# A change to a kernel

A Trainium2 kernel in Tile for eight cores. Each change is traced through the code before it is run; then its result is given, and at the end why.

## The inputs

From the reference program:

~~~python
D_MODEL = 1024
BATCH = 1
SEQ = 1024
DEPTH = 1
CHUNK = 64
N_MIXERS = 3
RMS_EPS = 1e-6
POOL_WINDOWS = (2, 4, 8, 16)
POOL_GROUPS = 4
POOL_GROUP_DIM = D_MODEL // POOL_GROUPS
GDN_HEADS = 8
GDN_HEAD_DIM = D_MODEL // GDN_HEADS
GDN_CONV = 4
FOX_HEADS = 8
FOX_HEAD_DIM = D_MODEL // FOX_HEADS
FOX_BLOCK = 128
MOE_GROUPS = 4
MOE_EXPERTS_PER_GROUP = 4
MOE_EXPERTS = MOE_GROUPS * MOE_EXPERTS_PER_GROUP
MOE_TOP_K = 2
MOE_D_FF = D_MODEL // 2
kernel_name = "hybrid_pool_gdn_fox_hmoe"
~~~

The reference program's inputs, by name, type and shape, before any split over the cores:

~~~text
x: bfloat16 [1, 1024, 1024]
norm_mix_g: bfloat16 [1, 1024]
norm_ffn_g: bfloat16 [1, 1024]
pool_w_in: bfloat16 [1, 1024, 1024]
pool_w_grp: bfloat16 [1, 4, 256, 256]
pool_scale: bfloat16 [1, 1024]
gdn_w_in: bfloat16 [0, 1024, 4112]
gdn_conv_w: bfloat16 [0, 4, 3072]
gdn_a_log: bfloat16 [0, 8]
gdn_dt_bias: bfloat16 [0, 8]
gdn_norm_g: bfloat16 [0, 128]
gdn_w_out: bfloat16 [0, 1024, 1024]
fox_w_in: bfloat16 [0, 1024, 4104]
fox_b_f: bfloat16 [0, 8]
fox_q_norm_g: bfloat16 [0, 128]
fox_k_norm_g: bfloat16 [0, 128]
fox_w_out: bfloat16 [0, 1024, 1024]
moe_w_group: bfloat16 [1, 1024, 4]
moe_b_group: bfloat16 [1, 4]
moe_w_router: bfloat16 [1, 1024, 16]
moe_b_router: bfloat16 [1, 16]
moe_w_gate: bfloat16 [1, 16, 1024, 512]
moe_w_up: bfloat16 [1, 16, 1024, 512]
moe_w_down: bfloat16 [1, 16, 512, 1024]
~~~

## The kernel

This version passes the check below.

~~~python
import ml_dtypes
import numpy as np
from contextlib import ExitStack
import concourse.bass as bass
import concourse.tile as tile
from concourse import mybir
from concourse.masks import make_identity
from concourse.replica_groups import CoreAddress, get_dma_mask_from_physical, logical_to_physical_core_id
F32 = mybir.dt.float32
BF16 = mybir.dt.bfloat16
U32 = mybir.dt.uint32
I32 = mybir.dt.int32
ACT = mybir.ActivationFunctionType
ALU = mybir.AluOpType
AX = mybir.AxisListType
ENG = mybir.EngineType
CAP = 32
QCOL = ((0, 256), (256, 512), (512, 768), (768, 1024))
NQ = len(QCOL)
EPS = 1e-6
WINDOWS = (2, 4, 8, 16)
def input_shard_spec():
    ax = ("core_a", "core_b", "hbm")
    return {
        "moe_w_gate": (None, ax, None, None),
        "moe_w_up": (None, ax, None, None),
        "moe_w_down": (None, ax, None, None),
    }
BW = 128 + 16 + 16
def pool_tables():
    t = np.zeros((2, 128, 4, BW), np.float64)
    for v in range(2):
        for g, w in enumerate(WINDOWS):
            for i in range(128):
                n = min(i + 1, w) if v == 0 else w
                for r in range(max(0, i - w + 1), i + 1):
                    t[v, r, g, i] += 1.0 / n
                t[v, i, g, i] -= 1.0
            if v:
                for row in range(128):
                    for i in range(16):
                        if row % 16 - 16 > i - w:
                            t[v, row, g, 128 + i] = 1.0 / w
    b = t.astype(ml_dtypes.bfloat16)
    b[:, :, :, 144:160] = (t[:, :, :, 0:16] - b[:, :, :, 0:16].astype(np.float64)).astype(ml_dtypes.bfloat16)
    return b.reshape(2, 128, 4 * BW)
def kernel(tc, ins, outs):
    nc = tc.nc
    V, S, G, T, SP = nc.vector, nc.scalar, nc.gpsimd, nc.tensor, nc.sync
    x, out = ins["x"], outs[0]
    out2 = out[0] if len(out.shape) == 3 else out
    with ExitStack() as es:
        cst = es.enter_context(tc.sbuf_pool(name="cst", bufs=1))
        wrk = es.enter_context(tc.sbuf_pool(name="wrk", bufs=2))
        psp = es.enter_context(tc.psum_pool(name="psp", bufs=3))
        psx = es.enter_context(tc.psum_pool(name="psx", bufs=1))
        def sb(shape, dt, name):
            return cst.tile(shape, dt, name=name)
        def ps(shape, dt=F32):
            return psp.tile(shape, dt, name="ps", tag="ps")
        pas = [psx.tile([128, 2, 8, CAP], F32, name=f"pa{i}") for i in range(2)]
        prb = psx.tile([128, 512], F32, name="pr")
        pr = prb[:, 0:20]
        pcs = [psx.tile([128, 512], F32, name=f"pc{i}") for i in range(2)]
        es.enter_context(tc.manual_schedule())
        xs = sb([128, 1024], BF16, "xs")
        xh = sb([16, 1024], BF16, "xh")
        win = [sb([128, 8, 256], BF16, f"win{g}") for g in range(4)]
        wgrp = sb([128, 4, 2, 256], BF16, "wgrp")
        win_v = ins["pool_w_in"][0].rearrange("(p k) c -> p k c", k=8)
        bt = sb([128, 4, BW], BF16, "bt")
        bt_d = nc.inline_tensor(pool_tables(), name="pool_tab")
        g1u = sb([128, 8], BF16, "g1u")
        scb = sb([128, 1024], BF16, "scb")
        srow = sb([1, 1024], BF16, "srow")
        wown = sb([128, 1024], BF16, "wown")
        wq = sb([128, 256], BF16, "wq")
        vec = sb([128, 2, 8], BF16, "vec")
        wra = sb([128, 8, 4], BF16, "wra")
        wrb = sb([128, 8, 16], BF16, "wrb")
        bias = sb([128, 20], BF16, "bias")
        wg = [sb([128, 8, 512], BF16, f"wg{j}") for j in range(2)]
        wu = [sb([128, 8, 512], BF16, f"wu{j}") for j in range(2)]
        wd = [sb([128, 4, 1024], BF16, f"wd{j}") for j in range(2)]
        def load_win(g, k0=0, k1=8, eng=SP):
            return eng.dma_start(out=win[g][:, k0:k1], in_=win_v[:, k0:k1, g * 256:(g + 1) * 256])
        def load_up(t, nm, j, eng, g0=0, g1=4):
            return eng.dma_start(out=t[:].rearrange("p (g e) c -> p g (e c)", g=4)[:, g0:g1],
                                 in_=ins[nm][0, j].rearrange("(g p e) c -> p g (e c)", g=4, p=128)[:, g0:g1])
        def load_dn(j, eng):
            return eng.dma_start(out=wd[j][:], in_=ins["moe_w_down"][0, j].rearrange("(f p) c -> p f c", p=128))
        gpe = "(g p e) -> p g e"
        S.dma_start(out=g1u[:], in_=ins["norm_mix_g"][0].rearrange("(p k) -> p k", k=8))
        S.dma_start(out=vec[:, 0].rearrange("p (g e) -> p g e", g=4), in_=ins["norm_ffn_g"][0].rearrange(gpe, g=4, p=128))
        S.dma_start(out=vec[:, 1].rearrange("p (g e) -> p g e", g=4), in_=ins["pool_scale"][0].rearrange(gpe, g=4, p=128))
        pid = SP.partition_id()
        SP.dma_start(out=xs[:], in_=x[0, bass.ds(pid * 128, 128), :])
        SP.dma_start(out=xh[:], in_=x[0, bass.ds(((pid + 7) % 8) * 128 + 112, 16), :])
        SP.dma_start(out=wq[:], in_=ins["pool_w_grp"][0].rearrange("g (p e) c -> g e p c", e=2)[
            bass.ds(pid // 2, 1), bass.ds(pid % 2, 1)].rearrange("g e p c -> (g e p) c"))
        load_win(3, 0, 4)
        load_win(3, 4, 8)
        load_win(1)
        SP.dma_start(out=wown[:], in_=ins["pool_w_in"][0].rearrange("(p k) c -> k p c", k=8)[bass.ds(pid, 1)].rearrange("k p c -> (k p) c"))
        SP.dma_start(out=bt[:].rearrange("p g c -> p (g c)"), in_=bt_d[bass.ds((pid + 7) // 8, 1)].rearrange("v p c -> (v p) c"))
        def hold(dmas, name, reason):
            for d in dmas:
                tc.add_manual_dep(d.ins, name, mybir.DependencyInfo(
                    mybir.DependencyClass.Sync, mybir.DependencyReason.DATA), reason=reason)
        onesb = sb([128, 128], BF16, "onesb")
        V.memset(onesb[:], 1.0)
        wtile = sb([128, 512], BF16, "wtile")
        V.memset(wtile[:], 0.0)
        epst = sb([128, 1], F32, "epst")
        V.memset(epst[:], EPS)
        onef = sb([16, 128], F32, "onef")
        V.memset(onef[:], 1.0)
        for t in pas:
            V.memset(t[:], 0.0)
        warm = sb([128, 2], F32, "warm")
        S.activation(out=warm[:, 0:1], in_=epst[:], func=ACT.Sqrt)
        def dummy(n, bank=None):
            for _ in range(n):
                pw = ps([128, 512])[:] if bank is None else bank[:].rearrange("p i r c -> p (i r c)")
                T.matmul(pw, lhsT=wtile[:, 0:128], rhs=wtile[:], start=True, stop=True)
        dummy(7)
        idb = sb([128, 128], BF16, "idb")
        G.affine_select(out=idb[:], in_=onesb[:], pattern=[[1, 128]], compare_op=ALU.is_equal,
                        fill=0.0, base=0, channel_multiplier=-1)
        rep = sb([16, 8, 16], F32, "rep")
        G.affine_select(out=rep[:], in_=onef[:].rearrange("p (a b) -> p a b", a=8), pattern=[[0, 8], [1, 16]],
                        compare_op=ALU.is_equal, fill=0.0, base=0, channel_multiplier=-1)
        G.dma_start(out=wrb[:].rearrange("p (g e) c -> p g (e c)", g=4), in_=ins["moe_w_router"][0].rearrange("(g p e) c -> p g (e c)", g=4, p=128))
        G.dma_start(out=wra[:].rearrange("p (g e) c -> p g (e c)", g=4), in_=ins["moe_w_group"][0].rearrange("(g p e) c -> p g (e c)", g=4, p=128))
        G.dma_start(out=srow[:], in_=ins["pool_scale"][:, :])
        gpid = nc.gpsimd.partition_id()
        G.dma_start(out=bias[:, 0:4], in_=ins["moe_b_group"][0:1, :].broadcast_to([128, 4]))
        G.dma_start(out=bias[:, 4:20], in_=ins["moe_b_router"][0:1, :].broadcast_to([128, 16]))
        upt = sb([128, 128], BF16, "upt")
        G.affine_select(out=upt[:], in_=onesb[:], pattern=[[1, 128]], compare_op=ALU.is_gt,
                        fill=0.0, base=0, channel_multiplier=-1)
        io16 = sb([128, 16], F32, "io16")
        G.iota(io16[:], pattern=[[1, 16]], base=0, channel_multiplier=0, allow_small_or_imprecise_dtypes=True)
        iosl = sb([128, CAP], BF16, "iosl")
        G.iota(iosl[:], pattern=[[1, CAP]], base=-128, channel_multiplier=0, allow_small_or_imprecise_dtypes=True)
        L8 = sb([128, 8], F32, "L8")
        V.memset(L8[:], -3.0e38)
        xr = [sb([128, 8, 8, CAP], BF16, f"xr{j}") for j in range(2)]
        yr0 = [sb([128, 2, 512], BF16, f"yr0{b}") for b in range(2)]
        yr1 = [sb([128, 2, c1 - c0], BF16, f"yr1{q}") for q, (c0, c1) in enumerate(QCOL)]
        og = [sb([128, 8, c1 - c0], BF16, f"og{q}") for q, (c0, c1) in enumerate(QCOL)]
        cr = sb([16, 8, 2], F32, "cr")
        vr = sb([128, 8, 80], BF16, "vr")
        qr = sb([128, 4, 2, 2, 20], BF16, "qr")
        ca = sb([16, 8, 16], F32, "ca")
        g1f = sb([128, 8], F32, "g1f")
        V.tensor_copy(g1f[:], g1u[:])
        pm = [ps([128, 4, 128], BF16) for _ in range(2)]
        for k in range(8):
            T.transpose(pm[k // 4][:, k % 4, :], xs[:, k::8], idb[:])
        ph = ps([128, 8, 16], BF16)
        for k in range(8):
            T.transpose(ph[:, k, :], xh[:, k::8], idb[0:16, 0:16])
        wqT = sb([128, 2, 128], BF16, "wqT")
        def q_tr():
            pt = pcs[0][:, 0:128].bitcast(BF16).rearrange("p (e c) -> p e c", e=2)
            for et in range(2):
                T.transpose(pt[:, et], wq[:, et::2], idb[:])
            S.copy(wqT[:], pt)
        ss = sb([128, 2], F32, "ss")
        junk = sb([128, 1024], BF16, "junk")
        S.activation(out=junk[:], in_=xs[:], func=ACT.Square, accum_out=ss[:, 0:1])
        q_tr()
        xhi = [sb([128, 4, 128], BF16, f"xhi{i}") for i in range(2)]
        xlo = [sb([128, 4, 128], BF16, f"xlo{i}") for i in range(2)]
        xgh = sb([128, 8, 16], F32, "xgh")
        xhl = sb([128, 8, 32], BF16, "xhl")
        rs1 = sb([128, 2], F32, "rs1")
        xg = sb([128, 4, 128], F32, "xg")
        g1b = [g1f[:, 4 * i:4 * i + 4].unsqueeze(2).broadcast_to([128, 4, 128]) for i in range(2)]
        V.tensor_tensor(out=xhi[0][:], in0=pm[0][:], in1=g1b[0], op=ALU.mult)
        V.tensor_tensor(out=xg[:], in0=pm[1][:], in1=g1b[1], op=ALU.mult)
        V.tensor_tensor(out=xgh[:], in0=ph[:], in1=g1f[:].unsqueeze(2).broadcast_to([128, 8, 16]), op=ALU.mult)
        S.copy(xhi[1][:], xg[:])
        S.copy(xhl[:, :, 0:16], xgh[:])
        V.tensor_tensor(out=xhl[:, :, 16:32], in0=xgh[:], in1=xhl[:, :, 0:16], op=ALU.subtract)
        S.activation(out=rs1[:, 0:1], in_=ss[:, 0:1], func=ACT.Sqrt, bias=epst[:], scale=1.0 / 1024)
        V.reciprocal(out=rs1[:, 0:1], in_=rs1[:, 0:1])
        S.activation(out=junk[0:16], in_=xh[:], func=ACT.Square, accum_out=ss[0:16, 1:2])
        prs = prb[:, 300:301]
        xT = sb([128, 8, 128], BF16, "xT")
        def rstd_halo():
            T.matmul(prs, lhsT=rep[:].rearrange("p a b -> p (a b)"), rhs=ss[0:16, 1:2], start=True, stop=True)
            S.activation(out=rs1[:, 1:2], in_=prs, func=ACT.Sqrt, bias=epst[:], scale=1.0 / 1024)
            V.reciprocal(out=rs1[:, 1:2], in_=rs1[:, 1:2])
        def scale_rows():
            for b in range(2):
                T.matmul(pcs[b][:], lhsT=onesb[0:1, :], rhs=srow[:, b * 512:(b + 1) * 512], start=True, stop=True)
            S.copy(scb[:, 0:512], pcs[0][:])
            V.tensor_copy(scb[:, 512:1024], pcs[1][:])
        def x_lo(k0, k1):
            for k in range(k0, k1):
                V.scalar_tensor_tensor(out=xlo[0][:, k], in0=pm[0][:, k], scalar=g1f[:, k:k + 1], in1=xhi[0][:, k],
                                       op0=ALU.mult, op1=ALU.subtract)
            if k0 == 0:
                G.tensor_tensor(out=xlo[1][:], in0=xg[:], in1=xhi[1][:], op=ALU.subtract)
        uh = sb([128, 4, 256], BF16, "uh")
        ul = sb([128, 4, 256], BF16, "ul")
        hh = sb([128, 4, 256], BF16, "hh")
        hl = sb([128, 4, 256], BF16, "hl")
        zh = sb([128, 4, 2, 128], BF16, "zh")
        zl = sb([128, 4, 2, 128], BF16, "zl")
        ssq = sb([128, 4], F32, "ssq")
        wgs = sb([128, 4, 2, 256], BF16, "wgs")
        def u_mm(g):
            pu = pas[(3, 1, 2, 0).index(g) % 2][:].rearrange("p i r c -> p (i r c)")[:, 0:256]
            pv = ps([128, 256])[:] if g != 1 else prb[:, 0:256]
            def own():
                for k in range(8):
                    T.matmul(pu, lhsT=xhi[k // 4][:, k % 4], rhs=win[g][:, k], start=(k == 0), stop=(k == 7))
                    if g == 3 and k == 3:
                        q_mm()
                        x_tr()
            def halo():
                for s in range(2):
                    for j in range(4):
                        T.matmul(pv[32 * j:32 * j + 32], lhsT=xhl[:, 4 * s + j], rhs=win[g][:, 4 * s + j],
                                 start=(s == 0), stop=(s == 1))
            def ev(i, p, a, b):
                S.activation(out=a[:, g], in_=p, func=ACT.Copy, scale=rs1[:, i:i + 1])
                V.scalar_tensor_tensor(out=b[:, g], in0=p, scalar=rs1[:, i:i + 1], in1=a[:, g],
                                       op0=ALU.mult, op1=ALU.subtract)
            if g == 3:
                own()
                halo()
                ev(0, pu, uh, ul)
                yield
                rstd_halo()
                ev(1, pv, hh, hl)
            else:
                halo()
                own()
                ev(1, pv, hh, hl)
                ev(0, pu, uh, ul)
        def z_mm(g):
            pz = ps([128, 2, 128])
            for ct in range(2):
                T.matmul(pz[:, ct], lhsT=uh[:, g, ct::2], rhs=bt[:, g, 0:128], start=True, stop=False)
                T.matmul(pz[:, ct, 0:16], lhsT=hh[:, g, ct::2], rhs=bt[:, g, 128:144], start=False, stop=False)
                T.matmul(pz[:, ct, 0:16], lhsT=hl[:, g, ct::2], rhs=bt[:, g, 128:144], start=False, stop=False)
                if g:
                    T.matmul(pz[:, ct, 0:16], lhsT=uh[:, g, ct::2], rhs=bt[:, g, 144:160], start=False, stop=False)
                T.matmul(pz[:, ct], lhsT=ul[:, g, ct::2], rhs=bt[:, g, 0:128], start=False, stop=True)
            S.copy(zh[:, g], pz[:])
            V.tensor_tensor(out=zl[:, g], in0=pz[:], in1=zh[:, g], op=ALU.subtract)
        def y_mm(g):
            c = slice(g * 256, (g + 1) * 256)
            py = pcs[g // 2][:, g % 2 * 256:g % 2 * 256 + 256]
            T.matmul(py, lhsT=idb[:], rhs=xs[:, c], start=True, stop=False)
            for ct in range(2):
                T.matmul(py, lhsT=zh[:, g, ct, :], rhs=wgs[:, g, ct, :], start=False, stop=(ct == 1))
            for ct in range(2):
                T.matmul(pr, lhsT=zh[:, g, ct, :], rhs=qh[:, g, ct, :], start=False, stop=False)
                T.matmul(pr, lhsT=zh[:, g, ct, :], rhs=ql[:, g, ct, :], start=False, stop=False)
                T.matmul(pr, lhsT=zl[:, g, ct, :], rhs=qh[:, g, ct, :], start=False, stop=(g == 0 and ct == 1))
            S.activation(out=junk[:, c], in_=py, func=ACT.Square, accum_out=ssq[:, g:g + 1])
        vf = sb([128, 2, 8], F32, "vf")
        wf = sb([128, 8, 20], F32, "wf")
        whl = sb([128, 8, 2, 20], BF16, "whl")
        wh, wl = whl[:, :, 0, :], whl[:, :, 1, :]
        qf = sb([128, 2, 20], F32, "qf")
        qhl = sb([128, 2, 2, 20], BF16, "qhl")
        q32 = sb([128, 20], F32, "q32")
        qs = sb([128, 2, 20], BF16, "qs")
        qh, ql = qr[:, :, :, 0, :], qr[:, :, :, 1, :]
        def q_prep():
            k = bass.ds(gpid // 2 * 2, 2)
            G.tensor_copy(vf[:], vec[:])
            G.tensor_tensor(out=vf[:, 1, :], in0=vf[:, 0, :], in1=vf[:, 1, :], op=ALU.mult)
            vb = vf[:, 1, k].unsqueeze(2)
            G.tensor_tensor(out=qf[:, :, 0:4], in0=wra[:, k], in1=vb.broadcast_to([128, 2, 4]), op=ALU.mult)
            G.tensor_tensor(out=qf[:, :, 4:20], in0=wrb[:, k], in1=vb.broadcast_to([128, 2, 16]), op=ALU.mult)
            G.tensor_copy(qhl[:, :, 0], qf[:])
            G.tensor_tensor(out=qhl[:, :, 1], in0=qf[:], in1=qhl[:, :, 0], op=ALU.subtract)
        def q_mm():
            pq = pcs[1][:, 0:40]
            for et in range(2):
                T.matmul(pq, lhsT=wqT[:, et], rhs=qhl[:, et], start=(et == 0), stop=(et == 1))
            V.tensor_reduce(out=q32[:], in_=pq.rearrange("p (h n) -> p n h", h=2), axis=AX.X, op=ALU.add)
            V.tensor_copy(qs[:, 0], q32[:])
            d = V.tensor_tensor(out=qs[:, 1], in0=q32[:], in1=qs[:, 0], op=ALU.subtract)
            hold((SP.dma_start(out=wgrp[:], in_=ins["pool_w_grp"][0].rearrange("g (p e) c -> p g e c", e=2)), load_win(2), load_win(0)),
                 d.ins.name, "Q goes first")
        def q_send():
            cc.remote_dma_broadcast_einops(qr[:].rearrange("p g c h n -> p (g c) (h n)"), qs[:].rearrange("p h n -> p (h n)"),
                                           remote_sem=sems[SL + 2], repeat="R p f -> S p R f")
            cc.wait_inc(sems[SL + 2], 16, acquire=[qr[:]])
        def pool_prep():
            vb = vf[:, 0, :].unsqueeze(2)
            G.tensor_tensor(out=wf[:, :, 0:4], in0=wra[:], in1=vb.broadcast_to([128, 8, 4]), op=ALU.mult)
            G.tensor_tensor(out=wf[:, :, 4:20], in0=wrb[:], in1=vb.broadcast_to([128, 8, 16]), op=ALU.mult)
            G.tensor_copy(wh, wf[:])
            G.tensor_tensor(out=wl, in0=wf[:], in1=wh, op=ALU.subtract)
        def scale_w():
            for g in (3, 1, 2, 0):
                G.tensor_tensor(out=wgs[:, g], in0=wgrp[:, g],
                                in1=scb[:, g * 256:(g + 1) * 256].unsqueeze(1).broadcast_to([128, 2, 256]), op=ALU.mult)
        woT = sb([128, 4, 2, 128], BF16, "woT")
        vs = sb([128, 80], BF16, "vs")
        sv = sb([128, 4, 20], BF16, "sv")
        def v_tr():
            pt = pas[0][:].rearrange("p i r c -> p (i r c)").bitcast(BF16).rearrange("p (g e c) -> p g e c", g=4, e=2)
            for g in range(4):
                for ct in range(2):
                    T.transpose(pt[:, g, ct, :], wown[:, g * 256 + ct:(g + 1) * 256:2], idb[:])
            S.copy(woT[:], pt)
        def v_mm():
            pv = pas[0][:].rearrange("p i r c -> p (i r c)")[:, 0:80].rearrange("p (g c) -> p g c", g=4)
            for g in range(4):
                for ct in range(2):
                    T.matmul(pv[:, g, :], lhsT=woT[:, g, ct, :], rhs=qh[:, g, ct, :], start=(ct == 0), stop=(ct == 1))
            d = V.tensor_copy(vs[:].rearrange("p (g c) -> p g c", g=4), pv)
            cc.remote_dma_broadcast_einops(vr[:], vs[:], remote_sem=sems[5], repeat="R p f -> S p R f")
            cc.wait_inc(sems[5], 16, acquire=[vr[:]])
            hold((load_up(wg[0], "moe_w_gate", 0, SP), load_up(wu[0], "moe_w_up", 0, SP), load_up(wg[1], "moe_w_gate", 1, SP)),
                 d.ins.name, "V goes first")
        def x_lo_logits():
            pv = ps([128, 4, 20])
            for k in range(8):
                T.matmul(pv[:], lhsT=xlo[k // 4][:, k % 4], rhs=vr[:, k, :], start=(k == 0), stop=(k == 7))
            V.tensor_scalar(out=sv[:], in0=pv[:], scalar1=rs1[:, 0:1], scalar2=None, op0=ALU.mult)
        def pool_lo():
            for g in range(4):
                T.matmul(pr, lhsT=bt[:, g, 0:128], rhs=sv[:, g, :], start=False, stop=False)
        def x_tr():
            px = ps([128, 8, 128], BF16)
            for k in range(8):
                T.transpose(px[:, k, :], xs[:, k // 2 * 256 + k % 2:k // 2 * 256 + 256:2], idb[:])
            V.tensor_copy(xT[:], px[:])
        def prx():
            for k in range(8):
                T.matmul(pr, lhsT=xT[:, k], rhs=wh[:, k, :], start=(k == 0), stop=False)
                T.matmul(pr, lhsT=xT[:, k], rhs=wl[:, k, :], start=False, stop=False)
        ec = es.enter_context(ExitStack())
        cc = ec.enter_context(tc.collective(
            replica_groups=[list(range(8))],
            shared_outs=[t[:] for t in (*xr, *yr0, *yr1, *og, cr, ca, vr, qr)],
            sems=6 + 2 + NQ + 2 * NQ + 3))
        sems = cc.sems
        SB, SY, SG, SL = 6, 8, 8 + NQ, 8 + 3 * NQ
        q_prep()
        u3 = u_mm(3)
        next(u3)
        next(u3, None)
        pool_prep()
        q_send()
        scale_rows()
        scale_w()
        list(u_mm(1))
        v_tr()
        z_mm(3)
        x_lo(0, 2)
        prx()
        v_mm()
        z_mm(1)
        y_mm(3)
        list(u_mm(2))
        x_lo(2, 4)
        list(u_mm(0))
        y_mm(1)
        x_lo_logits()
        z_mm(2)
        z_mm(0)
        y_mm(2)
        pool_lo()
        y_mm(0)
        k1, k8, kc, ki = [T.alloc_register(f"k{v}") for v in (1, 8, CAP, 8 * CAP)]
        for r, v in ((k1, 1), (k8, 8), (kc, CAP), (ki, 8 * CAP)):
            T.reg_mov(r, v)
        st = sb([128, 16], F32, "st")
        V.reduce_sum(out=st[:, 0:1], in_=ssq[:, 1:4], axis=AX.X)
        V.tensor_scalar(out=st[:, 1:2], in0=st[:, 0:1], scalar1=1.0 / 1024, scalar2=EPS, op0=ALU.mult, op1=ALU.add)
        rms = sb([128, 1], F32, "rms")
        rs2 = sb([128, 1], F32, "rs2")
        S.activation(out=rms[:], in_=ssq[:, 0:1], func=ACT.Sqrt, bias=st[:, 1:2], scale=1.0 / 1024)
        dummy(7)
        V.scalar_tensor_tensor(out=L8[:, 0:4], in0=bias[:, 0:4], scalar=rms[:], in1=prb[:, 0:4], op0=ALU.mult, op1=ALU.add)
        L16 = sb([128, 16], F32, "L16")
        V.scalar_tensor_tensor(out=L16[:], in0=bias[:, 4:20], scalar=rms[:], in1=prb[:, 4:20], op0=ALU.mult, op1=ALU.add)
        V.reciprocal(out=rs2[:], in_=rms[:])
        hn = sb([128, 1024], BF16, "hn")
        for b in range(2):
            S.activation(out=hn[:, b * 512:(b + 1) * 512], in_=pcs[b][:], func=ACT.Copy, scale=rs2[:])
        gm = sb([128, 8], F32, "gm")
        gi = sb([128, 8], U32, "gi")
        V.max(out=gm[:], in_=L8[:])
        V.max_index(out=gi[:], in_max=gm[:], in_values=L8[:])
        ne = sb([128, 4], F32, "ne")
        V.tensor_tensor(out=ne[:], in0=gi[:, 0:1].broadcast_to([128, 4]), in1=io16[:, 0:4], op=ALU.not_equal)
        el = sb([128, 16], F32, "el")
        V.scalar_tensor_tensor(out=el[:].rearrange("p (a b) -> p a b", a=4), in0=ne[:].unsqueeze(2).broadcast_to([128, 4, 4]),
                               scalar=-1.0e30, in1=L16[:].rearrange("p (a b) -> p a b", a=4), op0=ALU.mult, op1=ALU.add)
        em = sb([128, 8], F32, "em")
        ei = sb([128, 8], U32, "ei")
        V.max(out=em[:], in_=el[:])
        V.max_index(out=ei[:], in_max=em[:], in_values=el[:])
        oh = sb([128, 2, 16], BF16, "oh")
        V.tensor_tensor(out=oh[:], in0=ei[:, 0:2].unsqueeze(2).broadcast_to([128, 2, 16]),
                        in1=io16[:].unsqueeze(1).broadcast_to([128, 2, 16]), op=ALU.is_equal)
        sel = sb([128, 16], BF16, "sel")
        V.tensor_tensor(out=sel[:], in0=oh[:, 0], in1=oh[:, 1], op=ALU.add)
        pp = ps([128, 32])
        for o, m in ((0, upt), (16, onesb)):
            for i in range(2):
                T.matmul(pp[:, o:o + 16], lhsT=m[:], rhs=oh[:, i], start=(i == 0), stop=(i == 1))
        posm = sb([128, 16], BF16, "posm")
        V.scalar_tensor_tensor(out=posm[:], in0=sel[:], scalar=-128.0, in1=pp[:, 0:16], op0=ALU.mult, op1=ALU.add)
        S1 = sb([128, 2, 8, CAP], BF16, "S1")
        pv = posm[:].rearrange("p (s j) -> p j s", j=2)
        for j in range(2):
            V.tensor_tensor(out=S1[:, j], in0=pv[:, j].unsqueeze(2).broadcast_to([128, 8, CAP]),
                            in1=iosl[:].unsqueeze(1).broadcast_to([128, 8, CAP]), op=ALU.is_equal)
        cs = sb([16, 8, 2], F32, "cs")
        V.tensor_scalar(out=cs[:].rearrange("p s j -> p (s j)"), in0=pp[0:16, 16:32], scalar1=float(CAP), scalar2=1.0,
                        op0=ALU.min, op1=ALU.max)
        cc.remote_dma_broadcast_einops(cr[:], cs[:], remote_sem=sems[4], rearrange="R p S f -> S p R f")
        ds_ = [sb([128, 8, 8, CAP], BF16, f"ds{j}") for j in range(2)]
        g2f = vf[:, 0, :]
        ci = sb([1, 4, 8], I32, "ci")
        one8 = sb([1, 8], F32, "one8")
        V.memset(one8[:], 1.0)
        V.memset(ci[:, 2:4], 0)
        def widths():
            cc.wait_inc(sems[4], 16, acquire=[cr[:]])
            for j in range(2):
                V.tensor_tensor_scan(out=ci[:, j], data0=one8[:], data1=cr[0:1, :, j], initial=0.0, op0=ALU.mult, op1=ALU.add)
            V.tensor_reduce(out=ci[:, 2:4, 7], in_=cr[0:1].rearrange("p r e -> p e r"), axis=AX.X, op=ALU.max)
        for j in range(2):
            for a in range(4):
                pd = pas[a // 2] if a % 2 else ps([128, 2, 8, CAP])
                for e in range(2):
                    T.matmul(pd[:, e], lhsT=hn[:, a * 256 + e:(a + 1) * 256:2], rhs=S1[:, j], start=True, stop=True)
                k = 2 * a
                if a % 2 == 0:
                    V.tensor_tensor(out=ds_[j][:, :, k:k + 2, :].rearrange("p s e c -> p e s c"), in0=pd[:],
                                    in1=g2f[:, k:k + 2].unsqueeze(2).unsqueeze(3).broadcast_to([128, 2, 8, CAP]), op=ALU.mult)
                    if j == 1 and a == 0:
                        widths()
                else:
                    for e in range(2):
                        ev = S.activation(out=ds_[j][:, :, k + e, :], in_=pd[:, e], func=ACT.Copy, scale=g2f[:, k + e:k + e + 1])
                if a % 2:
                    kk = slice(2 * a - 2, 2 * a + 2)
                    cc.remote_dma_broadcast_einops(xr[j][:, :, kk, :].rearrange("p r k c -> p r (k c)"),
                                                   ds_[j][:, :, kk, :].rearrange("p s k c -> p s (k c)"),
                                                   remote_sem=sems[a // 2 if j == 0 else 2], rearrange="R p S f -> S p R f")
            gate_ins = ev
        dummy(2)
        for a in range(2):
            cc.wait_inc(sems[a], 16, acquire=[xr[0][:, :, 4 * a:4 * a + 4, :]])
        cc.wait_inc(sems[2], 32, acquire=[xr[1][:]])
        cf = sb([16, 16], F32, "cf")
        V.tensor_copy(cf[:], pp[0:16, 16:32])
        cc.remote_dma_broadcast_einops(ca[:], cf[:], remote_sem=sems[3], repeat="R p f -> S p R f")
        cc.wait_inc(sems[3], 16, acquire=[ca[:]])
        h32 = sb([128, 1024], F32, "h32")
        for b in range(2):
            S.copy(h32[:, b * 512:(b + 1) * 512], pcs[b][:])
        spk, sin, sout = [[T.shape_register(3 * j + i) for j in range(2)] for i in range(3)]
        def set_widths():
            _, n = nc.values_load_multi_w_load_instructions(
                ci[:, :, 7], engines=[ENG.PE], min_val=1, max_val=8 * CAP,
                skip_runtime_bounds_check_because="counts clipped to 1..CAP and the sums of 8 of them")
            e = (k1, k1)
            for j in range(2):
                T.move_shape([spk[j], sin[j], sout[j]], [[(k1, n[j]), e, e, e], [(k1, n[2 + j]), (ki, k8), e, e],
                                                         [(k1, n[2 + j]), (kc, k8), e, e]])
        xc = [sb([128, 8, 8 * CAP], BF16, f"xc{j}") for j in range(2)]
        hc = [sb([128, 4, 8 * CAP], BF16, f"hc{j}") for j in range(2)]
        offs = []
        def load_offs(*engs):
            _, o = nc.values_load_multi_w_load_instructions(ci[:, 0:2, 0:7], engines=engs, min_val=0, max_val=7 * CAP,
                skip_runtime_bounds_check_because="sums of at most 7 counts, each clipped to 1..CAP")
            offs[:] = [[0, *o[7 * j:7 * j + 7]] for j in range(2)]
        def pack(j, eng):
            for r in range(8):
                eng.tensor_copy(xc[j][:, :, bass.ds(offs[j][r], CAP)], xr[j][:, r])
        set_widths()
        load_offs(ENG.DVE, ENG.Pool)
        pack(0, V)
        pack(1, G)
        hold((load_up(wu[1], "moe_w_up", 1, SP, 0, 2), load_up(wu[1], "moe_w_up", 1, SP, 2, 4), load_dn(0, SP), load_dn(1, SP)),
             gate_ins.ins.name, "dispatch goes first")
        econ = sb([128, 5], F32, "econ")
        G.memset(econ[:], float(np.e))
        neg1 = sb([128, 1], F32, "neg1")
        G.memset(neg1[:], -1.0)
        gx = sb([128, 5], F32, "gx")
        ge = sb([128, 5], F32, "ge")
        G.tensor_scalar(out=gx[:, 0:4], in0=L8[:, 0:4], scalar1=gm[:, 0:1], scalar2=rs2[:], op0=ALU.subtract, op1=ALU.mult)
        G.tensor_scalar(out=gx[:, 4:5], in0=em[:, 1:2], scalar1=em[:, 0:1], scalar2=rs2[:], op0=ALU.subtract, op1=ALU.mult)
        G.tensor_tensor(out=ge[:], in0=econ[:], in1=gx[:], op=ALU.pow)
        S.activation(out=warm[:, 1:2], in_=rs2[:], func=ACT.Silu)
        G.tensor_tensor(out=st[:, 4:6], in0=ge[:, 0:2], in1=ge[:, 2:4], op=ALU.add)
        G.tensor_tensor(out=st[:, 6:7], in0=st[:, 4:5], in1=st[:, 5:6], op=ALU.add)
        G.tensor_scalar(out=st[:, 7:8], in0=ge[:, 4:5], scalar1=1.0, scalar2=st[:, 6:7], op0=ALU.add, op1=ALU.mult)
        gt = sb([128, 16], F32, "gt")
        gt2 = sb([128, 16], F32, "gt2")
        G.tensor_scalar(out=gt2[:], in0=oh[:, 1], scalar1=ge[:, 4:5], scalar2=None, op0=ALU.mult)
        G.tensor_tensor(out=gt2[:], in0=gt2[:], in1=oh[:, 0], op=ALU.add)
        G.tensor_tensor(out=st[:, 8:9], in0=st[:, 7:8], in1=neg1[:], op=ALU.pow)
        G.tensor_scalar(out=gt[:], in0=gt2[:], scalar1=st[:, 8:9], scalar2=None, op0=ALU.mult)
        Gm = sb([128, 2, 2, 8, 16], BF16, "Gm")
        gtv = gt[:].rearrange("p (s j) -> p j s", j=2)
        for j in range(2):
            for h in range(2):
                G.tensor_tensor(out=Gm[:, j, h], in0=S1[:, j, :, 16 * h:16 * h + 16],
                                in1=gtv[:, j].unsqueeze(2).broadcast_to([128, 8, 16]), op=ALU.mult)
        GT = sb([128, 4, 128], BF16, "GT")
        hh_ = [sb([128, 4, 2, 8, 16], BF16, f"hx{j}") for j in range(2)]
        def gate_up(j, f, how):
            fc = slice(f * 128, (f + 1) * 128)
            pa = pas[f % 2]
            for i, wt in enumerate((wg[j], wu[j])):
                for k in range(8):
                    po, xi = pa[:, i], xr[j][:, :, k, :]
                    if how == "packed":
                        po = po.rearrange("p r c -> p (r c)").shape_from_register(spk[j])
                        xi = xc[j][:, k].shape_from_register(spk[j])
                    elif how == "widest":
                        po, xi = po.shape_from_register(sout[j]), xi.shape_from_register(sin[j])
                    T.matmul(po, lhsT=wt[:, k, fc], rhs=xi, start=(k == 0), stop=(k == 7))
            sl = wrk.tile([128, 8, CAP], F32, name="sl")
            S.activation(out=sl[:], in_=pa[:, 0], func=ACT.Silu)
            if how == "packed":
                V.tensor_tensor(out=hc[j][:, f], in0=sl[:].rearrange("p r c -> p (r c)"),
                                in1=pa[:, 1].rearrange("p r c -> p (r c)"), op=ALU.mult)
            else:
                V.tensor_tensor(out=hh_[j][:, f].rearrange("p h r c -> p r h c"),
                                in0=sl[:].rearrange("p r (h c) -> p r h c", h=2),
                                in1=pa[:, 1].rearrange("p r (h c) -> p r h c", h=2), op=ALU.mult)
        def unpack(j, f0, f1):
            for r in range(8):
                V.tensor_copy(hh_[j][:, f0:f1, :, r, :],
                              hc[j][:, f0:f1, bass.ds(offs[j][r], CAP)].rearrange("p f (h c) -> p f h c", h=2))
        ys0 = [sb([128, 2, 512], BF16, f"ys0{b}") for b in range(2)]
        ys1 = [sb([128, 2, c1 - c0], BF16, f"ys1{q}") for q, (c0, c1) in enumerate(QCOL)]
        out_v = out2.rearrange("(r p) c -> p r c", p=128)
        def arms(engines):
            for arm in tc.SwitchCoreId(engines, n=128):
                me = arm.logical % 8
                phys = [logical_to_physical_core_id(arm.logical - me + r, 0) for r in range(8)]
                yield me, [CoreAddress.from_physical(p) for p in phys], [get_dma_mask_from_physical(phys[me], p) for p in phys]
        def give_back(cc, src, dst, sem, done=None):
            cc.remote_dma_broadcast_einops(dst[:].rearrange("p a c -> p (a c)"), src[:].rearrange("p a c -> p (a c)"),
                                           remote_sem=sem, rearrange="R (S a) f -> S (R a) f", local_sem=done)
            cc.wait_inc(sem, 16, acquire=[dst[:]])
        def down0(b, hs=(0, 1)):
            for h in hs:
                py = ps([128, 512])
                for f in range(4):
                    T.matmul(py[:], lhsT=hh_[0][:, f, h].rearrange("p r c -> p (r c)"), rhs=wd[0][:, f, b * 512:(b + 1) * 512],
                             start=(f == 0), stop=(f == 3))
                if h == 0:
                    V.tensor_copy(ys0[b][:, h, :], py[:])
                else:
                    S.copy(ys0[b][:, h, :], py[:])
        def down1(q):
            c0, c1 = QCOL[q]
            for h in range(2):
                py = ps([128, c1 - c0])
                for f in range(4):
                    T.matmul(py[:], lhsT=hh_[1][:, f, h].rearrange("p r c -> p (r c)"), rhs=wd[1][:, f, c0:c1],
                             start=(f == 0), stop=(f == 3))
                if h == 0:
                    V.tensor_copy(ys1[q][:, h, :], py[:])
                else:
                    ev = S.copy(ys1[q][:, h, :], py[:])
            return ev
        def combine_first(q):
            c0, c1 = QCOL[q]
            pf = pas[q][:].rearrange("p i r c -> p (i r c)") if q < 2 else pcs[q - 2][:]
            pf = pf[:, 0:c1 - c0]
            b, d = c0 // 512, c0 % 512
            for h in range(2):
                T.matmul(pf, lhsT=GT[:, h, :], rhs=yr0[b][:, h, d:d + c1 - c0], start=(h == 0), stop=False)
            return pf
        def combine_second(q, pf, dst, base):
            for h in range(2):
                T.matmul(pf, lhsT=GT[:, 2 + h, :], rhs=yr1[q][:, h, :], start=False, stop=(h == 1))
            V.tensor_tensor(out=dst, in0=pf, in1=base, op=ALU.add)
        done_inc = (2 + NQ) * nc.gpsimd.remote_dma_broadcast_local_sem_inc
        def gather(q):
            c0, c1 = QCOL[q]
            for me, at, masks in arms([ENG.Pool]):
                far = next(m for m in masks if m != 0xffff)
                mask, i = (0xffff & ~far, 0) if masks[0] != far else (far, 1)
                if me:
                    cc.remote_dma(og[q][:, me, :], og[q][:, 0, :], remote_sem=sems[SG + 2 * q + i], pid=at[0].pnc,
                                  routing_id=at[0].rid, dma_engine_mask=mask, local_sem=sems[SL + 1])
                    cc.wait_inc(sems[SL + 1], 8, acquire_for_writing=[og[q][:, 0, :]], block_collective=q == NQ - 1)
                else:
                    for i in range(2):
                        there = [r for r in range(1, 8) if (masks[r] == far) == i]
                        cc.wait_inc(sems[SG + 2 * q + i], 8 * len(there), acquire=[og[q][:, r:r + 1] for r in there])
        def store(*what, behind=None):
            for me, at, masks in arms([ENG.SP]):
                for q, i in what if me == 0 else ():
                    c0, c1 = QCOL[q]
                    there = [r for r in range(8) if (masks[r] != 0xffff) == i]
                    runs = [r for r in there if r - 1 not in there]
                    ds = [SP.dma_start(out=out_v[:, r:r + n, c0:c1], in_=og[q][:, r:r + n, :]) for r in runs
                          for n in [next(n for n in range(1, 9) if r + n not in there)]]
                    if behind is not None:
                        hold(ds, behind.ins.name, "the return goes first")
        gate_up(0, 0, "widest")
        cm = sb([1, 1], I32, "cm")
        V.tensor_reduce(out=cm[:], in_=ca[0:1].rearrange("p r e -> p (r e)"), axis=AX.X, op=ALU.max)
        gate_up(0, 1, "widest")
        for f in range(2, 4):
            gate_up(0, f, "packed")
        gate_up(1, 0, "packed")
        unpack(0, 2, 4)
        gate_up(1, 1, "packed")
        unpack(1, 0, 2)
        gate_up(1, 2, "packed")
        gate_up(1, 3, "packed")
        unpack(1, 2, 4)
        down0(0)
        give_back(cc, ys0[0], yr0[0], sems[SB], sems[SL])
        def second(q):
            ev = down1(q)
            give_back(cc, ys1[q], yr1[q], sems[SY + q], sems[SL])
            return ev
        def finish(q):
            combine_second(q, combine_first(q), og[q][:, 0, :], h32[:, QCOL[q][0]:QCOL[q][1]])
            gather(q)
        second(0)
        pg = ps([128, 4, 128], BF16)
        for j in range(2):
            for h in range(2):
                T.transpose(pg[:, 2 * j + h, :], Gm[:, j, h].rearrange("p s c -> p (s c)"), idb[:])
        V.tensor_copy(GT[:], pg[:])
        second(1)
        down0(1, (0,))
        finish(0)
        down0(1, (1,))
        give_back(cc, ys0[1], yr0[1], sems[SB + 1], sems[SL])
        ev = second(2)
        store((0, 0), behind=ev)
        finish(1)
        last = second(3)
        store((0, 1), (1, 0), (1, 1), behind=last)
        finish(2)
        store((2, 0), (2, 1))
        finish(3)
        store((3, 0), (3, 1))
        cc.wait_inc(sems[SL], done_inc, acquire_for_writing=[t[:] for t in (*ys0, *ys1)], block_collective=True)
        most = nc.values_load(cm[:], min_val=0, max_val=128)
        ec.close()
        groups = [list(range(8))]
        def slots(r):
            for j in range(2):
                V.scalar_tensor_tensor(out=S1[:, j], in0=pv[:, j].unsqueeze(2).broadcast_to([128, 8, CAP]), scalar=float(-CAP * r),
                                       in1=iosl[:].unsqueeze(1).broadcast_to([128, 8, CAP]), op0=ALU.add, op1=ALU.is_equal)
                for h in range(2):
                    V.tensor_tensor(out=Gm[:, j, h], in0=S1[:, j, :, 16 * h:16 * h + 16],
                                    in1=gtv[:, j].unsqueeze(2).broadcast_to([128, 8, 16]), op=ALU.mult)
            pg = ps([128, 4, 128], BF16)
            for j in range(2):
                for h in range(2):
                    T.transpose(pg[:, 2 * j + h, :], Gm[:, j, h].rearrange("p s c -> p (s c)"), idb[:])
            V.tensor_copy(GT[:], pg[:])
        def add_up():
            for q, (c0, c1) in enumerate(QCOL):
                combine_second(q, combine_first(q), h32[:, c0:c1], h32[:, c0:c1])
        def more(r):
            slots(r)
            for j in range(2):
                for k in range(8):
                    pd = ps([128, 8, CAP])
                    T.matmul(pd[:], lhsT=hn[:, k // 2 * 256 + k % 2:k // 2 * 256 + 256:2], rhs=S1[:, j], start=True, stop=True)
                    V.tensor_scalar(out=ds_[j][:, :, k, :], in0=pd[:], scalar1=g2f[:, k:k + 1], scalar2=None, op0=ALU.mult)
            with tc.collective(replica_groups=groups, shared_outs=[t[:] for t in (*xr, *yr0, *yr1)], sems=3 + NQ) as c2:
                for j in range(2):
                    c2.remote_dma_broadcast_einops(xr[j][:].rearrange("p r k c -> p r (k c)"),
                                                   ds_[j][:].rearrange("p s k c -> p s (k c)"),
                                                   remote_sem=c2.sems[0], rearrange="R p S f -> S p R f")
                c2.wait_inc(c2.sems[0], 32, acquire=[t[:] for t in xr])
                for j in range(2):
                    for f in range(4):
                        gate_up(j, f, "full")
                for b in range(2):
                    down0(b)
                    give_back(c2, ys0[b], yr0[b], c2.sems[1 + b])
                for q in range(NQ):
                    down1(q)
                    give_back(c2, ys1[q], yr1[q], c2.sems[3 + q])
                add_up()
        with tc.If(most > CAP):
            add_up()
            for r in range(1, 128 // CAP):
                more(r)
            for q, (c0, c1) in enumerate(QCOL):
                V.tensor_copy(hn[:, c0:c1], h32[:, c0:c1])
            with tc.collective(replica_groups=groups, shared_outs=[t[:] for t in og], sems=NQ) as c3:
                for q, (c0, c1) in enumerate(QCOL):
                    c3.remote_dma_broadcast_einops(og[q][:], hn[:, c0:c1], remote_sem=c3.sems[q], repeat="R p f -> S p R f")
                for q, (c0, c1) in enumerate(QCOL):
                    c3.wait_inc(c3.sems[q], 16, acquire=[og[q][:]])
                    SP.dma_start(out=out_v[:, :, c0:c1], in_=og[q][:])
~~~

## The check

Each version is built for the chip and then run in the instruction-level simulator with its race detector on. The run must end, and the outputs must be finite and agree with the reference within bounds. A version can fail by a data race, a semaphore race, a deadlock, NaN or inf, wrong values, a read of memory that it has not written, or a refusal by the build. The simulator fills memory that was never written with NaN and refuses most reads of bytes that still belong to an earlier tile. Tile gives a tile its slot at its first write; tiles of one tag take their slots in the order in which the code first writes them, while other ready work may be reordered; a deadlock over slots is found when the kernel is built.

## Change 1, to the kernel above

~~~diff
--- before.py
+++ after.py
@@ -464,8 +464,6 @@
         cc.remote_dma_broadcast_einops(ca[:], cf[:], remote_sem=sems[3], repeat="R p f -> S p R f")
         cc.wait_inc(sems[3], 16, acquire=[ca[:]])
         h32 = sb([128, 1024], F32, "h32")
-        for b in range(2):
-            S.copy(h32[:, b * 512:(b + 1) * 512], pcs[b][:])
         spk, sin, sout = [[T.shape_register(3 * j + i) for j in range(2)] for i in range(3)]
         def set_widths():
             _, n = nc.values_load_multi_w_load_instructions(
@@ -483,8 +481,14 @@
                 skip_runtime_bounds_check_because="sums of at most 7 counts, each clipped to 1..CAP")
             offs[:] = [[0, *o[7 * j:7 * j + 7]] for j in range(2)]
         def pack(j, eng):
+            before = []
             for r in range(8):
-                eng.tensor_copy(xc[j][:, :, bass.ds(offs[j][r], CAP)], xr[j][:, r])
+                c = eng.tensor_copy(xc[j][:, :, bass.ds(offs[j][r], CAP)], xr[j][:, r]).ins
+                for b in before if eng is V else ():
+                    tc.declare_no_dep(c, b, reason="one engine writes in order")
+                before.append(c)
+                if eng is V:
+                    V.memset(warm[0:1, 0:1], 0.0)
         set_widths()
         load_offs(ENG.DVE, ENG.Pool)
         pack(0, V)
@@ -617,6 +621,8 @@
         cm = sb([1, 1], I32, "cm")
         V.tensor_reduce(out=cm[:], in_=ca[0:1].rearrange("p r e -> p (r e)"), axis=AX.X, op=ALU.max)
         gate_up(0, 1, "widest")
+        for b in range(2):
+            S.copy(h32[:, b * 512:(b + 1) * 512], pcs[b][:])
         for f in range(2, 4):
             gate_up(0, f, "packed")
         gate_up(1, 0, "packed")
~~~

### Trace

1. Hunk by hunk.
 - Hunk 1 drops the two `S.copy(h32..., pcs[b][:])` after `cc.wait_inc(sems[3], ...)`.
 - Hunk 2 rewrites `pack`: for V only, each copy into `xc[0]` is declared independent of all earlier copies of the same call, and `V.memset(warm[0:1, 0:1], 0.0)` follows each copy. `pack(1, G)` keeps its dependencies.
 - Hunk 3 puts the two h32 copies after `gate_up(0, 1, "widest")`.
 - No semaphore, tag or new tile is involved.

2. The moved copies: who writes `pcs` between the old and new places? The residual and pool output went there in `y_mm`. From the old place to the new one, `gate_up(0, 0)` and `gate_up(0, 1)` write `pas[0]` and `pas[1]`, and `dummy` takes `ps` tiles. The next PE writes to `pcs` come from `combine_first(2)` and `combine_first(3)`, far below. Their start waits for the ScalarE read through tracked tile accesses. The banks are unchanged at the new point.

3. Who reads h32 first? `finish(0)` passes `h32[:, 0:256]` as `base`, after `second(1)`. Both halves are written before that in code order, so the dependency is recorded as write then read. `add_up` in the `tc.If` comes later still. ScalarE only gets the copies later in its queue, after the Silu of f=1. Those copies wait on nothing produced by later work, so no cycle is formed. This place closes.

4. `pack(0, V)`, by hand. The written slice is `bass.ds(offs[0][r], CAP)`, 32 columns, for 8 k rows. With illustrative counts 14, 18, 15, ..., the offsets are 0, 14, 32, ....
 - r=0 writes columns 0..31.
 - r=1 writes 14..45, overlapping 14..31.
 - r=2 writes 32..63, overlapping r=1 at 32..45.
 - r=7 writes 32 columns from the seventh sum, at most 224..255, inside 256.
The overlap is real: copy 1 must land after copy 0, else packed columns hold unused slots of sender 0.

5. What orders copy 1 after copy 0? The declared edge is gone, so no semaphore wait between them follows from xc. The queue is copy0, memset0, copy1, memset1, copy2. The Trainium skill's VectorE page says an operation does not start until the 8-stage pipe of the one before empties, but that this drain alone does not make a same-engine read-after-write safe; a semaphore or one intervening DVE operation removes the measured staleness. Exactly one DVE operation, memset0, now lies between. The PSUM page calls the VectorE queue strict FIFO. The hazard here is write after write, not a read of stale bytes.

6. Does the memset add order of its own? Memset1 writes the byte range of memset0, and no declaration removes that edge, so it remains tracked. Copies two apart thus have a tracked memset pair between them. For r=0 and r=1 only queue order plus the intervening operation applies; the same holds for r=6 and r=7. Whether the race detector demands a semaphore for neighbouring in-order writes is not shown in the printed lines. This remains the open risk.

7. Is the memset legal and harmless? `warm` is `[128, 2]` F32 in SBUF; `[0:1, 0:1]` is one element at partition 0, 4-byte aligned. The earlier writer is the Sqrt activation into `warm[:, 0:1]`, long complete and tracked. The later Silu writes `warm[:, 1:2]`, another column. Nobody reads `warm`. No value depends on it.

8. Readers of `xc[0]`: `gate_up(0, 2, "packed")` reads `xc[0][:, k]` through a register shape. The declarations name only pairs of copies; no edge from copy to matmul is removed. The reads therefore still follow the copies, the last one included. Columns read are n = the sum of the counts, all written by the eight slices, so no unwritten byte is met.

9. Sources: every copy reads `xr[0][:, r]`, acquired by `wait_inc(sems[0])` and `wait_inc(sems[1])` above `pack`. The declarations drop edges between copies only, so those waits stay. The first copy is ahead of the rest in the same queue, and `offs` is loaded before.

10. Weighing. The move of h32 closes on tracked reads of `pcs`. The riskiest new access is the overlapping write of copy r+1 over copy r; the line `V.memset(warm[0:1, 0:1], 0.0)` between them, with the FIFO and drain of VectorE, keeps their writes in order. A data race report on that pair is the leading alternative, since no semaphore covers neighbours. The forecast is a pass, with moderate confidence.

Verdict before the run: it passes the check (chance of passing: 58 in 100).

### Result

The version failed with a data race.

~~~text
concourse.bass_interp.WorkerRaceCondition: Worker process crashed during simulation: 1 (exit code 1), 3 (exit code 1), 6 (exit code 1), 7 (exit code 1)
Worker 1 raised bass_rust.RaceCondition: Single-core race (core 0)
WRITE(xc0_667) without proper synchronization with prior op WRITE(xc0_667) which is DVE instruction #65, but this WRITE is only synchronized with DVE instructions through #61.
Prior Instruction I-712 : DVE TensorCopy wait:S[DMAHOSTGEN0_88]>=32 out=[dt.bfloat16@xc0_667_set:[[2048, 128], [256, 8], [1, 32]]] in=[dt.bfloat16@xr0_194_set:[[2048, 128], [1, 256]]]  layer=timed_kernel
Current Instruction I-714 : DVE TensorCopy out=[dt.bfloat16@xc0_667_set:R[DVE_tmp_6593][[2048, 128], [256, 8], [1, 32]]] in=[dt.bfloat16@xr0_194_set+256:[[2048, 128], [1, 256]]]  update:S[DVE_88]++1 layer=timed_kernel
Prior Instruction Traceback:
File "kernel.py", line 494, in kernel
pack(0, V)
File "kernel.py", line 486, in pack
c = eng.tensor_copy(xc[j][:, :, bass.ds(offs[j][r], CAP)], xr[j][:, r]).ins
Current Instruction Traceback:
File "kernel.py", line 494, in kernel
pack(0, V)
File "kernel.py", line 486, in pack
c = eng.tensor_copy(xc[j][:, :, bass.ds(offs[j][r], CAP)], xr[j][:, r]).ins
~~~

## Why change 1 failed

Another version passed the same check. Against the failing version (the hunks that bear on the fault; 5 others are left out):

~~~diff
--- before.py
+++ after.py
@@ -141,8 +141,11 @@
                         fill=0.0, base=0, channel_multiplier=-1)
         io16 = sb([128, 16], F32, "io16")
         G.iota(io16[:], pattern=[[1, 16]], base=0, channel_multiplier=0, allow_small_or_imprecise_dtypes=True)
+        io2 = sb([128, 2, CAP], BF16, "io2")
+        G.iota(io2[:, 0], pattern=[[-1, CAP]], base=CAP - 1 - 128, channel_multiplier=0, allow_small_or_imprecise_dtypes=True)
+        G.iota(io2[:, 1], pattern=[[1, CAP]], base=-128, channel_multiplier=0, allow_small_or_imprecise_dtypes=True)
         iosl = sb([128, CAP], BF16, "iosl")
-        G.iota(iosl[:], pattern=[[1, CAP]], base=-128, channel_multiplier=0, allow_small_or_imprecise_dtypes=True)
+        G.tensor_copy(iosl[:].unsqueeze(1), io2[:, bass.ds(gpid // 4, 1)])
         L8 = sb([128, 8], F32, "L8")
         V.memset(L8[:], -3.0e38)
         xr = [sb([128, 8, 8, CAP], BF16, f"xr{j}") for j in range(2)]
@@ -464,32 +464,35 @@
         cc.remote_dma_broadcast_einops(ca[:], cf[:], remote_sem=sems[3], repeat="R p f -> S p R f")
         cc.wait_inc(sems[3], 16, acquire=[ca[:]])
         h32 = sb([128, 1024], F32, "h32")
-        spk, sin, sout = [[T.shape_register(3 * j + i) for j in range(2)] for i in range(3)]
+        spk = [T.shape_register(j) for j in range(2)]
         def set_widths():
             _, n = nc.values_load_multi_w_load_instructions(
                 ci[:, :, 7], engines=[ENG.PE], min_val=1, max_val=8 * CAP,
                 skip_runtime_bounds_check_because="counts clipped to 1..CAP and the sums of 8 of them")
             e = (k1, k1)
             for j in range(2):
-                T.move_shape([spk[j], sin[j], sout[j]], [[(k1, n[j]), e, e, e], [(k1, n[2 + j]), (ki, k8), e, e],
-                                                         [(k1, n[2 + j]), (kc, k8), e, e]])
-        xc = [sb([128, 8, 8 * CAP], BF16, f"xc{j}") for j in range(2)]
-        hc = [sb([128, 4, 8 * CAP], BF16, f"hc{j}") for j in range(2)]
+                T.move_shape([spk[j]], [[(k1, n[j]), e, e, e]])
+        xc = [sb([128, 8, 9 * CAP], BF16, f"xc{j}") for j in range(2)]
+        hc = [sb([128, 4, 9 * CAP], BF16, f"hc{j}") for j in range(2)]
+        for t in hc:
+            G.memset(t[:, :, 0:CAP], 0.0)
         offs = []
         def load_offs(*engs):
-            _, o = nc.values_load_multi_w_load_instructions(ci[:, 0:2, 0:7], engines=engs, min_val=0, max_val=7 * CAP,
+            _, o = nc.values_load_multi_w_load_instructions(ci[:, :, 0:7], engines=engs, min_val=0, max_val=7 * CAP,
                 skip_runtime_bounds_check_because="sums of at most 7 counts, each clipped to 1..CAP")
-            offs[:] = [[0, *o[7 * j:7 * j + 7]] for j in range(2)]
+            offs[:] = [o[7 * j:7 * j + 7] for j in range(2)]
+        def packed(t, j, r):
+            up = r // 4
+            return t[:, :, up * CAP:(up + 8) * CAP][:, :, bass.ds(offs[j][r - up], CAP)]
         def pack(j, eng):
-            before = []
-            for r in range(8):
-                c = eng.tensor_copy(xc[j][:, :, bass.ds(offs[j][r], CAP)], xr[j][:, r]).ins
-                for b in before if eng is V else ():
-                    tc.declare_no_dep(c, b, reason="one engine writes in order")
-                before.append(c)
+            half = [[], []]
+            for r in (3, 4, 2, 5, 1, 6, 0, 7):
+                c = eng.tensor_copy(packed(xc[j], j, r), xr[j][:, r]).ins
                 if eng is V:
+                    for b in half[1 - r // 4]:
+                        tc.declare_no_dep(c, b, reason="disjoint halves")
+                    half[r // 4].append(c)
                     V.memset(warm[0:1, 0:1], 0.0)
-        set_widths()
         load_offs(ENG.DVE, ENG.Pool)
         pack(0, V)
         pack(1, G)
~~~

The rule comes from the message: on VectorE a write over another write's bytes must be ordered by a wait or an explicit drain, even on one engine.

`pack(0, V)` writes 32 columns per sender, at offsets that are sums of counts clipped to 1..CAP. Sender 0 covers 0..31 and sender 1 starts at sender 0's count, so they overlap whenever that count is below 32. The overlap is intended: the later copy must win. `tc.declare_no_dep(c, b, ...)` removes the edge from which Tile would generate the wait. I-714 therefore has synchronized with DVE only through #61, while I-712 is #65. The `V.memset(warm[0:1, 0:1], 0.0)` between them touches other bytes, and I-714 does not depend on it. In the original kernel, which declares nothing here, the tracked edge protected the pair.

The repair, in `pack` and `packed`, declares independence only between halves and keeps the edges within a half. Senders 0..3 place reversed slots (`io2[:, 0]`) ending at CAP plus their inclusive sum and run 3, 2, 1, 0; senders 4..7 grow upward. The halves meet at CAP plus the sum of the first four counts and are truly disjoint. This cures the pair.

For a chip the matter is unclear: the VectorE page measured stale reads after writes, removed by one intervening operation, but no unsynchronized write over a write.

The trace in hindsight. Step 5 went wrong. It had the right pair and the missing wait, then rested on "Exactly one DVE operation, memset0, now lies between". That page's remark concerns measured reads after writes on silicon. It does not order two overlapping writes for a race detector. The step also left out that page's remark that a next operation which is not held starts earlier, so the drain step 10 leans on is no general fence. The same page says AWS's compiler wants a semaphore for a same-engine read-after-write.

Step 6 called the detector's demand "not shown in the printed lines", and step 10 turned that into a pass. The code did show that nothing orders the pair: `declare_no_dep` lifts the only edge between copies that step 4 had just found overlapping, and no tracked access links copy 1 to `memset0`.

Step 6's memset chain can at best order copies two apart, through memset1's wait on memset0 (not run). It never covers neighbours, so all seven neighbouring pairs are open, not only the two that step 6 lists.

The arithmetic of step 4 holds on recount. The message does not name the `h32` move of steps 2 and 3, and the printed hunks of the passing version do not put the copies back at their old place. Step 2 has one harmless slip: no `dummy` call lies between the old place and the new one, since `dummy(2)` comes before both.

To carry over. Where a change declares no dependency between writes on VectorE, compute the byte ranges: if neighbours overlap, queue order and an unrelated instruction between them do not satisfy the race detector.
